# A change to a kernel

A Trainium2 kernel in raw Bass. Each change is traced through the code before it is run; then its result is given, and at the end why.

## The inputs

From the reference program:

~~~python
D_MODEL = 2048
BATCH = 1
SEQ = 256
DEPTH = 1
N_BRANCH = 4
BRANCH_W = D_MODEL // N_BRANCH
NSA_HEADS = 8
NSA_KV_GROUPS = 2
NSA_HEAD_DIM = BRANCH_W // NSA_HEADS
CMP_LEN = 32
CMP_STRIDE = 16
SLC_BLOCK = 64
SLC_TOP_N = 16
WIN = 512
Q_BLOCK = 128
S5_GROUP = 16
S5_GROUPS = BRANCH_W // S5_GROUP
S5_STATE = 64
POOL_WINDOWS = (2, 4, 8, 16)
POOL_GROUPS = len(POOL_WINDOWS)
POOL_GROUP = BRANCH_W // POOL_GROUPS
RET_HEADS = 4
RET_HEAD_DIM = BRANCH_W // RET_HEADS
RET_CHUNK = 128
D_FF = 4 * D_MODEL
PLE_DIM = 256
NORM_EPS = 1e-6
NEG_INF = -1e30
FORCE_BONUS = 1e4
NSA_Q_COLS = NSA_HEADS * NSA_HEAD_DIM
NSA_KV_COLS = 6 * NSA_KV_GROUPS * NSA_HEAD_DIM
NSA_GATE_COLS = 3 * NSA_HEADS
SPLIT_SIZES = (NSA_Q_COLS, NSA_KV_COLS, NSA_GATE_COLS, BRANCH_W, BRANCH_W,
               BRANCH_W, BRANCH_W, BRANCH_W, BRANCH_W, N_BRANCH * D_MODEL)
IN_COLS = sum(SPLIT_SIZES)
kernel_name = "hybrid_nsa_s5_pool_retention_block"
~~~

The reference program's inputs, by name, type and shape:

~~~text
x: float32 [1, 256, 2048]
p: float32 [1, 1, 256, 256]
g_mix: float32 [1, 2048]
w_in: float32 [1, 2048, 12568]
w_cmp_k: float32 [1, 32, 64, 64]
w_cmp_v: float32 [1, 32, 64, 64]
s5_a_re: float32 [1, 32, 64]
s5_a_im: float32 [1, 32, 64]
s5_log_dt: float32 [1, 32]
s5_b_re: float32 [1, 32, 64, 16]
s5_b_im: float32 [1, 32, 64, 16]
s5_c_re: float32 [1, 32, 16, 64]
s5_c_im: float32 [1, 32, 16, 64]
s5_d: float32 [1, 512]
s5_w_glu: float32 [1, 512, 1024]
pool_w: float32 [1, 4, 128, 128]
pool_scale: float32 [1, 512]
w_branch: float32 [1, 4, 512, 2048]
w_out: float32 [1, 2048, 2048]
g_mlp: float32 [1, 2048]
w_mlp_up: float32 [1, 2048, 8192]
w_mlp_down: float32 [1, 8192, 2048]
w_ple_gate: float32 [1, 2048, 2048]
w_ple_proj: float32 [1, 256, 2048]
g_final: float32 [2048]
~~~

## The kernel

This version passes the check below. Parts that the changes do not touch are left out, as marked.

~~~python
import math
from contextlib import ExitStack
import numpy as np
import concourse.bass as bass
from concourse import mybir
F32 = mybir.dt.float32
F32R = mybir.dt.float32r
ALU = mybir.AluOpType
ACT = mybir.ActivationFunctionType
AX_X = mybir.AxisListType.X
P = 128
D = 2048
S = 256
TT = S // P
KT = D // P
CW = 512
TK = 2
NCH = D // CW
TPU = KT // TK
BW = D // 4
NH, NG, DH = 8, 2, 64
R = NH // NG
NCMP = (S - 32) // 16 + 1
CP = 32
RH, RD = 4, 128
SG, SN, SC = 32, 64, 16
ST = SG * SN // P
TH = P
EPS = 1e-6
NEG = -1e30
FF = 4 * D
NFG = FF // D
PD = 256
# ... lines 34 to 42 left out
ZS = RG0 + BW
NZ = -(-ZS // CW)
ZLAST = ZS - (NZ - 1) * CW
U_MG = NZ
U_GP = U_MG + 4 * NCH
U_BR = U_GP + 1
U_WO = U_BR + NCH
U_FF = U_WO + NCH
U_PG = U_FF + NFG * 2 * NCH
U_END = U_PG + NCH
TILES = U_END * TPU
T_MG = U_MG * TPU
G_MG = NZ
G_GP = G_MG + 4 * NCH
G_BR = G_GP + 2 + NCH
G_WO = G_BR + 4 * NCH
G_FF = G_WO + NCH
G_PG = G_FF + NFG * 2 * NCH
TP_RET, TP_GLU, TP_M = 0, 1, 2
TP_H = TP_M + NCH
TP_FF = TP_H + NCH
TP_P = TP_FF + NFG * NCH
RING = 4
AHEAD = RING - 1
LOADED = 7
A_BAND, A_POOL, A_QTR, A_KTR, A_CS, A_PCT = 2, 4, 7, 8, 9, 13
A_HEAD = [14 + 4 * i for i in range(NH)]
A_RTR = A_HEAD[-1] + 5
A_RS = [A_RTR + 2 + i for i in range(RH)]
A_U5 = A_RS[-1] + 2
A_RQUAD = A_U5 + 2
A_S5 = [A_RQUAD + 1 + 15 * i for i in range(4)]
A_END = 4 * NCH * TPU
def hybrid_layer(nc, a, out):
    ctx = ExitStack()
    with ctx:
        offset = [-(-nc.sbuf_base // 32) * 32]
        names = [0]
        def at(off, shape, dt=F32):
            names[0] += 1
            return nc.alloc_sbuf_tensor_at(f"sb{names[0]}", [P, *shape], dt, offset=off).ap()
        def size(shape):
            return 4 * int(np.prod(shape))
        class Region:
            def __init__(self, off, nbytes):
                self.off, self.end = off, off + nbytes
            def __call__(self, *shape, dt=F32):
                off, self.off = self.off, -(-(self.off + size(shape)) // 32) * 32
                assert self.off <= self.end, (self.off, self.end)
                return at(off, shape, dt)
        def region(nbytes):
            off = offset[0]
            offset[0] += nbytes
            return off, nbytes
        KB = 1024
        always = Region(*region(54 * KB))
# ... lines 99 to 105 left out
        ident = always(P)
        g_mix = always(KT)
        g_mlp = always(KT)
        s5_d = always(4)
        rstd = always(3, TT)
        ssq = always(3, TT)
        p_raw = always(TK, S)
        s5p = always(3, ST)
        small = always(40, ST)
        r = Region(*ra)
        u_hi, u_lo = r(KT, S, dt=F32R), r(KT, S, dt=F32R)
# ... lines 117 to 127 left out
        xin = r(TT, D)
        xt = r(KT, S)
# ... lines 130 to 138 left out
        w_cmp = m(32, P)
# ... lines 140 to 144 left out
        band = m(4, 2, S)
        w_pool = m(4, P)
        pool_s = m(4)
# ... lines 148 to 184 left out
        pp = r(TT, D)
# ... lines 186 to 189 left out
        pgate = at(rb[0], [4, TT * CW])
        g_fin = at(rc[0], [D])
        psum = [ctx.enter_context(nc.psum_tensor(f"ps{i}", [P, 2 * CW], F32)) for i in range(4)]
        acc = psum[:2]
        aux = psum[2:]
        def sem(name):
            return ctx.enter_context(nc.semaphore(name))
# ... lines 197 to 200 left out
        grp_free = sem("grp_free")
        tp_in = sem("tp_in")
        tp_hi = sem("tp_hi")
        tp_lo = sem("tp_lo")
        x_in = sem("x_in")
        xt_in = [sem(f"xt_in{i}") for i in range(4)]
        x_lo = sem("x_lo")
        x_hi = sem("x_hi")
        p_in = sem("p_in")
        const_in = sem("const_in")
        pool_in = sem("pool_in")
        cmp_in = sem("cmp_in")
# ... lines 213 to 215 left out
        fin_in = sem("fin_in")
        s5_in = sem("s5_in")
        rot_in = sem("rot_in")
        gate_out = [sem(f"gate_out{i}") for i in range(2)]
        gate_in = [sem(f"gate_in{i}") for i in range(4)]
        gate_used = sem("gate_used")
        out_sem = sem("out_stored")
        ssq_done = sem("ssq_done")
        var_done = sem("var_done")
        std_done = sem("std_done")
        rstd_done = sem("rstd_done")
        pt_in = sem("pt_in")
        pt_hi = sem("pt_hi")
        pt_lo = sem("pt_lo")
        dve = sem("dve_step")
        pl = sem("pool_step")
        z_dve = sem("z_dve")
        sg = {n: sem(n) for n in (
            "pool_band pool_copied pool_mixed pool_hi pool_lo "
            "cmp_tr cmp_copied cmp_sum cmp_sb xg_tr xg_sb kc_tr kc_sb q_tr q_sb k_tr k_sb "
# ... lines 236 to 238 left out
            "s5_dt s5_arg s5_exp s5_th s5_sin tab_done u5_tr u5_sb bu_done bu_used sh_done c_done y5_done y5_gelu y5_hi y5_lo "
            "glu_sig glu_done relu_done sq_done pg_sig merged_done br_tmp").split()}
        C = CW
        def tile_source(t_unit, kind, i, j):
            rows = slice(j * TK * P, (j + 1) * TK * P)
            return {
                "z": lambda: a["w_in"][rows, bass.ds(i * C, C)] if not isinstance(i, int)
                else a["w_in"][rows, i * C:(i + 1) * C],
            }[kind]().rearrange("(k p) n -> p k n", p=P)
        def cols(w, r0, c0, width=C):
            rows = slice(r0, r0 + TK * P) if isinstance(r0, int) else bass.ds(r0, TK * P)
            cs = slice(c0, c0 + width) if isinstance(c0, int) else bass.ds(c0, width)
            return w[rows, cs].rearrange("(k p) n -> p k n", p=P)
        def load_tile(sp, u, j, src, width=C):
            if not isinstance(u, int) or u * TPU + j >= RING:
                sp.wait_ge(lo_done, u * TPU + (j - RING + 1))
            s = j % RING
            sp.dma_start(raw[:, s, :].rearrange("p (k n) -> p k n", k=TK)[:, :, 0:width], src)\
                .then_inc(raw_in[s], 16)
        def split_hi(act, u, j):
            if isinstance(u, int) and u * TPU + j >= TILES:
                return
            act.wait_ge(raw_in[j % RING], u * (16 * TPU // RING) + 16 * (j // RING + 1))
            if not isinstance(u, int) or u * TPU + j >= RING:
                act.wait_ge(tile_used, u * TPU + (j - RING + 1))
            act.activation(whi[:, j % RING, :], raw[:, j % RING, :], ACT.Copy).then_inc(hi_done, 1)
        def split_lo(eng, u, j):
            if isinstance(u, int) and u * TPU + j >= TILES:
                return
            eng.wait_ge(hi_done, u * TPU + (j + 1))
            eng.tensor_tensor(wlo[:, j % RING, :], raw[:, j % RING, :], whi[:, j % RING, :].bitcast(F32),
                              ALU.subtract).then_inc(lo_done, 1)
        def products(pe, u, j, g, par, x_hi, x_lo, kt, first, last, width=C):
# ... lines 272 to 287 left out
        def group_ready(eng, u, j):
            eng.wait_ge(tile_used, u * TPU + (j + 1))
        def quad_in(pe, n, par, src):
            if not isinstance(n, int) or n >= 2:
                pe.wait_ge(tp_lo, n - 1)
            for k in range(4):
                for tt in range(TT):
                    mm = pe.transpose(aux[par][:, k * S + tt * P:k * S + (tt + 1) * P], src(k, tt), ident[:, :])
            mm.then_inc(tp_in, 1)
        def quad_hi(act, n, par, dst, scale=None):
            act.wait_ge(tp_in, n + 1)
            if scale is None:
                act.activation(dst.rearrange("p k t -> p (k t)"), aux[par][:, :], ACT.Copy).then_inc(tp_hi, 1)
                return
            for k in range(4):
                i = act.activation(dst[:, k, :], aux[par][:, k * S:(k + 1) * S], ACT.Copy, scale=scale[:, k:k + 1])
            i.then_inc(tp_hi, 1)
        def quad_lo(v, n, par, dst, hi, scale=None):
            v.wait_ge(tp_hi, n + 1)
            if scale is None:
                v.tensor_tensor(dst.rearrange("p k t -> p (k t)"), aux[par][:, :],
                                hi.rearrange("p k t -> p (k t)").bitcast(F32), ALU.subtract).then_inc(tp_lo, 1)
                return
            for k in range(4):
                i = v.scalar_tensor_tensor(out=dst[:, k, :], in0=aux[par][:, k * S:(k + 1) * S],
                                           scalar=scale[:, k:k + 1], in1=hi[:, k, :].bitcast(F32),
                                           op0=ALU.mult, op1=ALU.subtract)
            i.then_inc(tp_lo, 1)
        def features(x, tt, k):
            return x[:, tt, k * P:(k + 1) * P]
        def interleaved(step):
            at_tile = [0]
            def until(n):
                while at_tile[0] < min(n, A_END):
                    step(at_tile[0])
                    at_tile[0] += 1
            return until
        gate_mem = nc.dram_tensor("gate_mem", (4 * NCH, P, TT * CW), F32, kind="Internal").ap()
        block = ctx.enter_context(nc.Block())
        @block.sync
        def _(sp):
            sp.dma_start(ident[:, :], a["ident"]).then_inc(const_in, 16)
            sp.dma_start(g_mix[:, :], a["g_mix"]).then_inc(const_in, 16)
            sp.dma_start(g_mlp[:, :], a["g_mlp"]).then_inc(const_in, 16)
            sp.dma_start(s5p[:, :, :], a["s5p"]).then_inc(const_in, 16)
            sp.dma_start(s5_d[:, :], a["s5_d"]).then_inc(const_in, 16)
            for i in range(4):
                sp.dma_start(xt[:, 4 * i:4 * i + 4, :], a["xt"][4 * i * P:4 * (i + 1) * P, :]
                             .rearrange("(k p) t -> p k t", p=P)).then_inc(xt_in[i], 16)
            for i in range(NZ):
                width = C if i < NZ - 1 else ZLAST
                for j in range(TPU):
                    load_tile(sp, i, j, cols(a["w_mix"], j * TK * P, i * C, width), width)
                    if i == 0 and j == 3:
                        sp.dma_start(xin[:, :, :], a["x"].rearrange("(t p) d -> p t d", p=P)).then_inc(x_in, 16)
                        sp.dma_start(p_raw[:, :, :], a["pt"].rearrange("(k p) t -> p k t", p=P)).then_inc(p_in, 16)
            sp.wait_ge(x_lo, 8)
            sp.wait_ge(ssq_done, TT)
            sp.dma_start(band[:, :, :, :], a["band"]).then_inc(pool_in, 16)
            sp.dma_start(w_pool[:, :, :], a["w_pool"].rearrange("g c d -> c g d")).then_inc(pool_in, 16)
            sp.dma_start(pool_s[:, :], a["pool_scale"]).then_inc(pool_in, 16)
            sp.dma_start(w_cmp[:, :, :], a["w_cmp"]).then_inc(cmp_in, 16)
            def gate_tile(t):
                i, j = t // TPU, t % TPU
                load_tile(sp, U_MG + i, j, cols(a["w_in"], j * TK * P, ZS + (i % 4) * D + (i // 4) * C))
                if j == LOADED and i:
                    gate_store(i - 1)
            def gate_store(i):
                sp.wait_ge(grp_free, 2 * (G_MG + i + 1))
                sp.dma_start(gate_mem[i], gstage[:, i % 2, :]).then_inc(gate_out[i % 2], 16)
            until = interleaved(gate_tile)
# ... lines 359 to 377 left out
            def gate_load(n, b):
                sp.dma_start(gates[:, b, :], gate_mem[4 * n + b]).then_inc(gate_in[b], 16)
# ... lines 380 to 396 left out
            with sp.Fori(0, NFG) as g:
# ... lines 398 to 400 left out
                for n in range(NCH):
                    for j in range(TPU):
                        load_tile(sp, g * (2 * NCH) + (U_FF + NCH + n), j,
                                  cols(a["w_down"], g * D + j * TK * P, n * C))
            sp.dma_start(g_fin[:, :], a["g_final"]).then_inc(fin_in, 16)
            for n in range(NCH):
                for j in range(TPU):
                    load_tile(sp, U_PG + n, j, cols(a["w_pg"], j * TK * P, n * C))
            sp.wait_ge(z_dve, 1)
            sp.dma_start(out.rearrange("(t p) d -> p t d", p=P), h[:, :, :]).then_inc(out_sem, 16)
            sp.wait_ge(out_sem, 16)
        @block.tensor
        def _(pe):
            pe.wait_ge(const_in, 80)
            for i in range(NZ):
                width = C if i < NZ - 1 else ZLAST
                for j in range(TPU):
                    if i == 0:
                        pe.wait_ge(x_lo, j + 1)
                    products(pe, i, j, i, i % 2, u_hi, u_lo, j * TK, j == 0, j == TPU - 1, width)
            def hidden_in(k):
                pe.wait_ge(grp_free, 2 * (G_WO + k + 1))
                quad_in(pe, TP_H + k, (TP_H + k) % 2, lambda kk, tt: features(h, tt, 4 * k + kk))
            def last_in(k):
                pe.wait_ge(grp_free, 2 * (G_PG - NCH + k + 1))
                quad_in(pe, TP_P + k, (TP_P + k) % 2, lambda kk, tt: features(h, tt, 4 * k + kk))
            def gate_tile(t):
                i, j = t // TPU, t % TPU
                products(pe, U_MG + i, j, G_MG + i, (G_MG + i) % 2, u_hi, u_lo, j * TK, j == 0, j == TPU - 1)
            until = interleaved(gate_tile)
            until(A_BAND)
            pe.wait_ge(grp_free, 2 * NZ)
            pe.wait_ge(pool_in, 48)
            for g in range(4):
                pe.matmul(aux[0][:, g * S:(g + 1) * S], z[:, 0, PL0 + g * P:PL0 + (g + 1) * P],
                          band[:, g, 0, :], start=True, stop=False)
# ... lines 437 to 448 left out
            mm.then_inc(sg["pool_mixed"], 1)
            pe.wait_ge(cmp_in, 16)
            pe.wait_ge(sg["cmp_copied"], 1)
            o = aux[1][:, C:C + NG * NCMP].rearrange("p (g n) -> p g n", g=NG)
# ... lines 453 to 487 left out
            def scores(hd):
                lo = DH * (hd % 2)
                if hd >= 1:
                    pe.wait_ge(sg["sc_exp"], 4 * hd)
                for tt in (1, 0):
                    for i in range(2):
                        n = (tt + 1) * P
                        o = (0 if tt else C) + i * n
                        mm = pe.matmul(aux[0][:, o:o + n], q_t[lo:lo + DH, hd // 2, tt * P:(tt + 1) * P],
                                       k_t[lo:lo + DH, i, 0:n], start=True, stop=True)
                mm.then_inc(sg["sc_done"], 1)
# ... lines 499 to 553 left out
            def ret_scores(hd):
                if hd >= 2:
                    pe.wait_ge(sg["rs_dec"], hd - 1)
                b = (hd % 2) * C
                pe.matmul(aux[0][:, b:b + S], rk_t[:, hd, 0:P], rq_t[:, hd, :], start=True, stop=True)
                pe.matmul(aux[0][:, b + S:b + 3 * P], rk_t[:, hd, P:S], rq_t[:, hd, P:S],
                          start=True, stop=True).then_inc(sg["rs_done"], 1)
# ... lines 561 to 599 left out
            def s5_outputs(n):
                q, hf = n // TT, n % TT
                if hf == 0 and q >= 2:
                    pe.wait_ge(sg["y5_done"], q - 1)
                pe.wait_ge(sg["sh_done"], n + 1)
                for i in range(4):
                    o = aux[1][32 * i:32 * i + 32, (q % 2) * C + hf * P:(q % 2) * C + (hf + 1) * P]
                    pe.matmul(o, s5_c[:, 0, 4 * q + i, :], vr[:, i, :], start=True, stop=False)
                    mm = pe.matmul(o, s5_c[:, 1, 4 * q + i, :], vi[:, i, :], start=False, stop=True)
                mm.then_inc(sg["c_done"], 1)
# ... lines 610 to 628 left out
            def merged_in(n):
                pe.wait_ge(sg["merged_done"], n + 1)
                quad_in(pe, TP_M + n, n % 2, lambda k, tt: merged[:, tt * C + k * P:tt * C + (k + 1) * P])
# ... lines 632 to 649 left out
            def mlp_group(g, first, final):
                for n in range(2 * NCH):
                    up = n < NCH
                    for j in range(TPU):
                        if first and n == 0 and j in (0, TPU - 2):
                            pe.wait_ge(tp_lo, TP_H + (NCH if j else NCH - 1))
                        if n == NCH and j in (0, TPU - 2):
                            pe.wait_ge(tp_lo, g * NCH + (TP_FF + (NCH if j else NCH - 1)))
                        products(pe, g * (2 * NCH) + (U_FF + n), j, g * (2 * NCH) + (G_FF + n), (G_FF + n) % 2,
                                 v_hi if up else f_hi, v_lo if up else f_lo, j * TK, j == 0, j == TPU - 1)
                        if first and n == 0 and j == 3:
                            hidden_in(NCH - 1)
                        if j == 3 and 1 <= n <= NCH:
                            pe.wait_ge(sg["sq_done"], g * NCH + n)
                            rl = relu[(n - 1) % 2]
                            quad_in(pe, g * NCH + (TP_FF + n - 1), (TP_FF + n - 1) % 2,
                                    lambda k, tt: rl[:, tt * C + k * P:tt * C + (k + 1) * P])
                        if final and j == 3 and n > NCH:
                            last_in(n - NCH - 1)
# ... lines 669 to 672 left out
            for n in range(NCH):
                for j in range(TPU):
                    g = G_PG + n
                    if n == 0 and j in (0, TPU - 2):
                        pe.wait_ge(tp_lo, TP_P + (NCH if j else NCH - 1))
                    products(pe, U_PG + n, j, g, g % 2, v_hi, v_lo, j * TK, j == 0, j == TPU - 1)
                    if n == 0 and j == 3:
                        last_in(NCH - 1)
        @block.scalar
        def _(act):
            act.wait_ge(const_in, 80)
            for k in range(KT):
                if k % 4 == 0:
                    act.wait_ge(xt_in[k // 4], 16)
                i = act.activation(u_hi[:, k, :], xt[:, k, :], ACT.Copy, scale=g_mix[:, k:k + 1])
                if k % TK == TK - 1:
                    i.then_inc(x_hi, 1)
            for j in range(AHEAD):
                split_hi(act, 0, j)
            act.wait_ge(x_in, 16)
            for tt in range(TT):
                act.activation(xsq[:, tt, :], xin[:, tt, :], ACT.Square, accum_out=ssq[:, 0, tt:tt + 1])\
                    .then_inc(ssq_done, 1)
            act.wait_ge(var_done, 1)
            act.activation(rstd[:, 0, :], ssq[:, 0, :], ACT.Sqrt).then_inc(std_done, 1)
            act.wait_ge(rstd_done, 1)
            for i in range(NZ):
                for j in range(TPU):
                    split_hi(act, i, j + AHEAD)
                group_ready(act, i, TPU - 1)
                width = C if i < NZ - 1 else ZLAST
                act.activation(z[:, 0, i * C:i * C + width], acc[i % 2][:, 0:width], ACT.Copy,
                               scale=rstd[:, 0, 0:1]).then_inc(grp_free, 1)
                if i == 1:
                    act.activation(small[:, 0, :], s5p[:, 2, :], ACT.Exp).then_inc(sg["s5_dt"], 1)
                if i == 2:
                    act.wait_ge(sg["s5_arg"], 1)
                    act.activation(small[:, 2, :], small[:, 1, :], ACT.Exp).then_inc(sg["s5_exp"], 1)
# ... lines 711 to 714 left out
            def gate_tile(t):
                i, j = t // TPU, t % TPU
                split_hi(act, U_MG + i, j + AHEAD)
                if j == TPU - 1:
                    group_ready(act, U_MG + i, j)
                    if i >= 2:
                        act.wait_ge(gate_out[i % 2], 16 * (i // 2))
                    for tt in range(TT):
                        act.activation(gstage[:, i % 2, tt * C:(tt + 1) * C],
                                       acc[(G_MG + i) % 2][:, tt * C:(tt + 1) * C],
                                       ACT.Sigmoid, scale=rstd[:, 0, tt:tt + 1]).then_inc(grp_free, 1)
# ... lines 726 to 805 left out
            def merged_hi(n):
                quad_hi(act, TP_M + n, n % 2, m_hi[:, 4 * n:4 * n + 4, :])
            def hidden_hi(k):
                quad_hi(act, TP_H + k, (TP_H + k) % 2, v_hi[:, 4 * k:4 * k + 4, :], g_mlp[:, 4 * k:4 * k + 4])
            def last_hi(k):
                quad_hi(act, TP_P + k, (TP_P + k) % 2, v_hi[:, 4 * k:4 * k + 4, :])
# ... lines 812 to 823 left out
            def mlp_group(g, first, final):
                for n in range(2 * NCH):
                    u = g * (2 * NCH) + (U_FF + n)
                    for j in range(TPU):
                        split_hi(act, u, j + AHEAD)
                        if j == 4 and 1 <= n <= NCH:
                            quad_hi(act, g * NCH + (TP_FF + n - 1), (TP_FF + n - 1) % 2, f_hi[:, 4 * n - 4:4 * n, :])
                        if first and n == 0 and j == 4:
                            hidden_hi(NCH - 1)
                            for tt in range(TT):
                                if tt:
                                    act.wait_ge(ssq_done, TT + tt)
                                act.activation(junk[:, :], h[:, tt, :], ACT.Square, accum_out=ssq[:, 1, tt:tt + 1])\
                                    .then_inc(ssq_done, 1)
                        if first and n == 0 and j == TPU - 1:
                            act.wait_ge(var_done, 2)
                            act.activation(rstd[:, 1, :], ssq[:, 1, :], ACT.Sqrt).then_inc(std_done, 1)
                            act.wait_ge(rstd_done, 2)
                        if final and j == 4 and n > NCH:
                            last_hi(n - NCH - 1)
                    if n < NCH:
                        group_ready(act, u, TPU - 1)
                        for tt in range(TT):
                            act.activation(relu[n % 2][:, tt * C:(tt + 1) * C],
                                           acc[(G_FF + n) % 2][:, tt * C:(tt + 1) * C], ACT.Relu,
                                           scale=rstd[:, 1, tt:tt + 1]).then_inc(grp_free, 1)
            mlp_group(0, True, False)
            with act.Fori(1, NFG - 1) as g:
                mlp_group(g, False, False)
            mlp_group(NFG - 1, False, True)
            for n in range(NCH):
                for j in range(TPU):
                    split_hi(act, U_PG + n, j + AHEAD)
                    if n == 0 and j == 4:
                        last_hi(NCH - 1)
                group_ready(act, U_PG + n, TPU - 1)
                act.activation(pgate[:, n, :], acc[(G_PG + n) % 2][:, :], ACT.Sigmoid).then_inc(grp_free, 2)
            for tt in range(TT):
                act.wait_ge(sg["pg_sig"], 1)
                act.activation(pp[:, tt, :], h[:, tt, :], ACT.Square, accum_out=ssq[:, 2, tt:tt + 1])\
                    .then_inc(ssq_done, 1)
            act.wait_ge(var_done, 3)
            act.activation(rstd[:, 2, :], ssq[:, 2, :], ACT.Sqrt).then_inc(std_done, 1)
        @block.gpsimd
        def _(gp):
            gp.wait_ge(lo_done, T_MG)
            with gp.Fori(0, 4 * NCH) as i:
                for j in range(TPU):
                    split_lo(gp, i + U_MG, j)
        @block.vector
        def _(v):
            done = [0]
            def link(ins):
                done[0] += 1
                ins.then_inc(dve, 1)
                v.wait_ge(dve, done[0])
            def inv_std(n, count):
                v.wait_ge(ssq_done, TT * (n + 1))
                v.tensor_scalar(ssq[:, n, :], ssq[:, n, :], 1.0 / count, EPS, ALU.mult, ALU.add).then_inc(var_done, 1)
                v.wait_ge(std_done, n + 1)
                v.reciprocal(rstd[:, n, :], rstd[:, n, :]).then_inc(rstd_done, 1)
            sm = lambda i: small[:, i, :]
            def s5_angles():
                v.wait_ge(sg["s5_dt"], 1)
                v.tensor_tensor(sm(1), s5p[:, 0, :], sm(0), ALU.mult).then_inc(sg["s5_arg"], 1)
                link(v.tensor_tensor(sm(3), s5p[:, 1, :], sm(0), ALU.mult))
                magic = 1.5 * 2.0 ** 23
                link(v.tensor_scalar(sm(4), sm(3), 1.0 / (2 * math.pi), magic, ALU.mult, ALU.add))
                link(v.tensor_scalar(sm(4), sm(4), -magic, None, ALU.add))
                p1 = 6.28125
                p2 = math.floor((2 * math.pi - p1) * 2 ** 20) / 2 ** 20
                p3 = 2 * math.pi - p1 - p2
                src = 3
                for part in (p1, p2, p3):
                    link(v.scalar_tensor_tensor(out=sm(5), in0=sm(4), scalar=-part, in1=sm(src), op0=ALU.mult, op1=ALU.add))
                    src = 5
                top = float(np.nextafter(np.float32(math.pi), np.float32(0)))
                link(v.tensor_scalar(sm(6), sm(5), top, -top, ALU.min, ALU.max))
                link(v.tensor_scalar(sm(7), sm(6), -1.0, None, ALU.mult))
                link(v.tensor_tensor(sm(7), sm(6), sm(7), ALU.max))
                v.tensor_scalar(sm(7), sm(7), -1.0, math.pi / 2, ALU.mult, ALU.add).then_inc(sg["s5_th"], 1)
            def s5_coefficients():
                v.wait_ge(sg["s5_sin"], 2)
                v.wait_ge(sg["s5_exp"], 1)
                link(v.tensor_tensor(sm(10), sm(2), sm(9), ALU.mult))
                link(v.tensor_scalar(sm(10), sm(10), -1.0, None, ALU.add))
                link(v.tensor_tensor(sm(11), sm(2), sm(8), ALU.mult))
                link(v.tensor_tensor(sm(12), s5p[:, 0, :], s5p[:, 0, :], ALU.mult))
                link(v.tensor_tensor(sm(13), s5p[:, 1, :], s5p[:, 1, :], ALU.mult))
                link(v.tensor_tensor(sm(14), sm(12), sm(13), ALU.add))
                link(v.reciprocal(sm(14), sm(14)))
                link(v.tensor_tensor(sm(12), sm(10), s5p[:, 0, :], ALU.mult))
                link(v.tensor_tensor(sm(13), sm(11), s5p[:, 1, :], ALU.mult))
                link(v.tensor_tensor(sm(12), sm(12), sm(13), ALU.add))
                link(v.tensor_tensor(sm(15), sm(12), sm(14), ALU.mult))
                link(v.tensor_tensor(sm(12), sm(11), s5p[:, 0, :], ALU.mult))
                link(v.tensor_tensor(sm(13), sm(10), s5p[:, 1, :], ALU.mult))
                link(v.tensor_tensor(sm(12), sm(12), sm(13), ALU.subtract))
                link(v.tensor_tensor(sm(16), sm(12), sm(14), ALU.mult))
                link(v.tensor_copy(sm(20), sm(9)))
                link(v.tensor_copy(sm(21), sm(8)))
                for k in range(6):
                    c0, s0, c1, s1 = (20 + 2 * k + i for i in range(4))
                    link(v.tensor_tensor(sm(12), sm(c0), sm(c0), ALU.mult))
                    link(v.tensor_tensor(sm(13), sm(s0), sm(s0), ALU.mult))
                    link(v.tensor_tensor(sm(c1), sm(12), sm(13), ALU.subtract))
                    link(v.tensor_tensor(sm(12), sm(c0), sm(s0), ALU.mult))
                    link(v.tensor_scalar(sm(s1), sm(12), 2.0, None, ALU.mult))
            for k in range(KT):
                if k % TK == 0:
                    v.wait_ge(x_hi, k // TK + 1)
                i = v.scalar_tensor_tensor(out=u_lo[:, k, :], in0=xt[:, k, :], scalar=g_mix[:, k:k + 1],
                                           in1=u_hi[:, k, :].bitcast(F32), op0=ALU.mult, op1=ALU.subtract)
                if k % TK == TK - 1:
                    i.then_inc(x_lo, 1)
            for j in range(AHEAD):
                split_lo(v, 0, j)
            inv_std(0, D)
            v.wait_ge(rstd_done, 1)
            for i in range(NZ):
                for j in range(TPU):
                    if i * TPU + j + AHEAD < NZ * TPU:
                        split_lo(v, i, j + AHEAD)
                group_ready(v, i, TPU - 1)
                width = C if i < NZ - 1 else ZLAST
                v.tensor_scalar(z[:, 1, i * C:i * C + width], acc[i % 2][:, C:C + width], rstd[:, 0, 1:2], None,
                                ALU.mult).then_inc(grp_free, 1)
                if i == 1:
                    s5_angles()
                if i == 4:
                    s5_coefficients()
            v.wait_ge(sg["pool_hi"], 4)
            for g in range(4):
                i = v.scalar_tensor_tensor(out=o_lo[:, 8 + g, :], in0=aux[0][:, g * S:(g + 1) * S],
# ... lines 958 to 979 left out
            def bc_mask(which, tt):
                return cmask[:, which, tt:tt + 1, :].to_broadcast([P, NH, CP])
# ... lines 982 to 1158 left out
            def merged_lo(n):
                quad_lo(v, TP_M + n, n % 2, m_lo[:, 4 * n:4 * n + 4, :], m_hi[:, 4 * n:4 * n + 4, :])
            def hidden_lo(k):
                quad_lo(v, TP_H + k, (TP_H + k) % 2, v_lo[:, 4 * k:4 * k + 4, :], v_hi[:, 4 * k:4 * k + 4, :],
                        g_mlp[:, 4 * k:4 * k + 4])
            def last_lo(k):
                quad_lo(v, TP_P + k, (TP_P + k) % 2, v_lo[:, 4 * k:4 * k + 4, :], v_hi[:, 4 * k:4 * k + 4, :])
# ... lines 1166 to 1187 left out
            def add_residual(n, par):
                hc = h[:, :, n * C:(n + 1) * C]
                v.tensor_tensor(hc, acc[par][:, :].rearrange("p (t n) -> p t n", t=TT), hc, ALU.add)\
                    .then_inc(grp_free, 2)
# ... lines 1192 to 1202 left out
            def mlp_group(g, first, final):
                for n in range(2 * NCH):
                    u = g * (2 * NCH) + (U_FF + n)
                    for j in range(TPU):
                        split_lo(v, u, j + AHEAD)
                        if j == 4 and 1 <= n <= NCH:
                            quad_lo(v, g * NCH + (TP_FF + n - 1), (TP_FF + n - 1) % 2, f_lo[:, 4 * n - 4:4 * n, :],
                                    f_hi[:, 4 * n - 4:4 * n, :])
                        if first and n == 0 and j == 4:
                            hidden_lo(NCH - 1)
                        if first and n == 0 and j == TPU - 1:
                            inv_std(1, D)
                        if final and j == 4 and n > NCH:
                            last_lo(n - NCH - 1)
                    if n < NCH:
                        v.wait_ge(grp_free, g * (4 * NCH) + 2 * (G_FF + n + 1))
                        rl = relu[n % 2]
                        v.tensor_tensor(rl[:, :], rl[:, :], rl[:, :], ALU.mult).then_inc(sg["sq_done"], 1)
                    else:
                        group_ready(v, u, TPU - 1)
                        add_residual(n - NCH, (G_FF + n) % 2)
            mlp_group(0, True, False)
            with v.Fori(1, NFG - 1) as g:
                mlp_group(g, False, False)
            mlp_group(NFG - 1, False, True)
            for n in range(NCH):
                for j in range(TPU):
                    split_lo(v, U_PG + n, j + AHEAD)
                    if n == 0 and j == 4:
                        last_lo(NCH - 1)
                v.wait_ge(grp_free, 2 * (G_PG + n + 1))
                ga = pgate[:, n, :].rearrange("p (t n) -> p t n", t=TT)
                hc = h[:, :, n * C:(n + 1) * C]
                link(v.tensor_tensor(ga, ga, pp[:, :, n * C:(n + 1) * C], ALU.mult))
                link(v.tensor_tensor(hc, hc, ga, ALU.add))
            v.sem_inc(sg["pg_sig"], 1)
            inv_std(2, D)
            v.wait_ge(rstd_done, 3)
            v.wait_ge(fin_in, 16)
            for tt in range(TT):
                i = v.scalar_tensor_tensor(out=h[:, tt, :], in0=h[:, tt, :], scalar=rstd[:, 2, tt:tt + 1],
                                           in1=g_fin[:, :], op0=ALU.mult, op1=ALU.mult)
            i.then_inc(z_dve, 1)
def band_matrix():
    t = np.arange(S)
    out = np.zeros((S, 4, S), np.float32)
    for g, w in enumerate((2, 4, 8, 16)):
        inside = (t[None, :] >= t[:, None]) & (t[None, :] < t[:, None] + w)
        out[:, g] = inside / np.minimum(t + 1, w)[None, :] - (t[None, :] == t[:, None])
    return np.ascontiguousarray(out.reshape(TT, P, 4, S).transpose(1, 2, 0, 3))
def rotation():
    angle = np.repeat(1.0 / 10000.0 ** np.linspace(0.0, 1.0, RD // 2), 2)
    angle = np.arange(S)[:, None] * angle[None, :]
    sign = np.where(np.arange(RD) % 2 == 0, -1.0, 1.0)
    both = np.stack([np.cos(angle), np.sin(angle) * sign]).reshape(2, TT, P, RD)
    return np.ascontiguousarray(both.transpose(2, 0, 1, 3).astype(np.float32))
def decays():
    gamma = 1.0 - 2.0 ** (-5.0 - np.arange(RH))
    rel = np.arange(S)[None, :] - np.arange(P)[:, None]
    d = np.where(rel >= 0, gamma[:, None, None] ** np.maximum(rel, 0), 0.0) * RD ** -0.5
    d = np.concatenate([d, d[:, :, :P]], axis=2)
    return np.ascontiguousarray(d.transpose(1, 0, 2).astype(np.float32))
def compressed_mask():
    t, n = np.arange(S)[:, None], np.arange(CP)[None, :]
    seen = (n < NCMP) & (16 * n + 31 <= t)
    both = np.stack([np.where(seen, 0.0, NEG), seen.astype(np.float64)]).reshape(2, TT, P, CP)
    return np.ascontiguousarray(both.transpose(2, 0, 1, 3).astype(np.float32))
def kernel(x, p, g_mix, w_in, w_cmp_k, w_cmp_v, s5_a_re, s5_a_im, s5_log_dt, s5_b_re, s5_b_im,
# ... lines 1271 to 1276 left out
    def by_partition(v):
        return np.ascontiguousarray(np.asarray(v).reshape(-1, P).T)
    def states(v):
        return np.asarray(v)[0].reshape(ST, P).T
    w_cmp = np.zeros((P, 32, P), f32)
# ... lines 1282 to 1296 left out
    w_in = np.asarray(w_in)[0]
# ... lines 1298 to 1314 left out
    aps = {k[3:]: nc.dram_tensor(k, v.shape, mybir.dt.from_np(v.dtype), kind="ExternalInput").ap()
           for k, v in arrays.items()}
    out = nc.dram_tensor("out", (S, D), F32, kind="ExternalOutput").ap()
# ... lines 1318 to 1321 left out
~~~

## The check

Each version is built for the chip and then run in the instruction-level simulator with its race detector on. The run must end, and the outputs must be finite and agree with the reference within bounds. A version can fail by a data race, a semaphore race, a deadlock, NaN or inf, wrong values, a read of memory that it has not written, or a refusal by the build. The simulator fills memory that was never written with NaN and refuses most reads of bytes that still belong to an earlier tile.

## Change 1, to the kernel above

~~~diff
--- before.py
+++ after.py
@@ -109,6 +109,7 @@
         s5_d = always(4)
         rstd = always(3, TT)
         ssq = always(3, TT)
+        ssq_last = always(TT, NCH)
         p_raw = always(TK, S)
         s5p = always(3, ST)
         small = always(40, ST)
@@ -204,6 +205,7 @@
         tp_lo = sem("tp_lo")
         x_in = sem("x_in")
         xt_in = [sem(f"xt_in{i}") for i in range(4)]
+        g_in = sem("g_in")
         x_lo = sem("x_lo")
         x_hi = sem("x_hi")
         p_in = sem("p_in")
@@ -219,17 +221,20 @@
         gate_out = [sem(f"gate_out{i}") for i in range(2)]
         gate_in = [sem(f"gate_in{i}") for i in range(4)]
         gate_used = sem("gate_used")
+        h_done = sem("h_done")
+        h_weighted = sem("h_weighted")
+        last_ssq = sem("last_ssq")
+        out_dve = sem("out_dve")
+        out_act = sem("out_act")
         out_sem = sem("out_stored")
         ssq_done = sem("ssq_done")
         var_done = sem("var_done")
         std_done = sem("std_done")
         rstd_done = sem("rstd_done")
-        pt_in = sem("pt_in")
         pt_hi = sem("pt_hi")
         pt_lo = sem("pt_lo")
         dve = sem("dve_step")
         pl = sem("pool_step")
-        z_dve = sem("z_dve")
         sg = {n: sem(n) for n in (
             "pool_band pool_copied pool_mixed pool_hi pool_lo "
             "cmp_tr cmp_copied cmp_sum cmp_sb xg_tr xg_sb kc_tr kc_sb q_tr q_sb k_tr k_sb "
@@ -239,12 +244,6 @@
             "s5_dt s5_arg s5_exp s5_th s5_sin tab_done u5_tr u5_sb bu_done bu_used sh_done c_done y5_done y5_gelu y5_hi y5_lo "
             "glu_sig glu_done relu_done sq_done pg_sig merged_done br_tmp").split()}
         C = CW
-        def tile_source(t_unit, kind, i, j):
-            rows = slice(j * TK * P, (j + 1) * TK * P)
-            return {
-                "z": lambda: a["w_in"][rows, bass.ds(i * C, C)] if not isinstance(i, int)
-                else a["w_in"][rows, i * C:(i + 1) * C],
-            }[kind]().rearrange("(k p) n -> p k n", p=P)
         def cols(w, r0, c0, width=C):
             rows = slice(r0, r0 + TK * P) if isinstance(r0, int) else bass.ds(r0, TK * P)
             cs = slice(c0, c0 + width) if isinstance(c0, int) else bass.ds(c0, width)
@@ -326,27 +325,30 @@
         block = ctx.enter_context(nc.Block())
         @block.sync
         def _(sp):
-            sp.dma_start(ident[:, :], a["ident"]).then_inc(const_in, 16)
-            sp.dma_start(g_mix[:, :], a["g_mix"]).then_inc(const_in, 16)
-            sp.dma_start(g_mlp[:, :], a["g_mlp"]).then_inc(const_in, 16)
-            sp.dma_start(s5p[:, :, :], a["s5p"]).then_inc(const_in, 16)
-            sp.dma_start(s5_d[:, :], a["s5_d"]).then_inc(const_in, 16)
-            for i in range(4):
-                sp.dma_start(xt[:, 4 * i:4 * i + 4, :], a["xt"][4 * i * P:4 * (i + 1) * P, :]
-                             .rearrange("(k p) t -> p k t", p=P)).then_inc(xt_in[i], 16)
+            sp.dma_start(g_mix[:, :], a["g_mix"]).then_inc(g_in, 16)
             for i in range(NZ):
                 width = C if i < NZ - 1 else ZLAST
                 for j in range(TPU):
+                    if i == 0:
+                        sp.dma_start(xt[:, TK * j:TK * (j + 1), :], cols(a["xt"], j * TK * P, 0, S))\
+                            .then_inc(xt_in[j % 4], 16)
                     load_tile(sp, i, j, cols(a["w_mix"], j * TK * P, i * C, width), width)
-                    if i == 0 and j == 3:
-                        sp.dma_start(xin[:, :, :], a["x"].rearrange("(t p) d -> p t d", p=P)).then_inc(x_in, 16)
-                        sp.dma_start(p_raw[:, :, :], a["pt"].rearrange("(k p) t -> p k t", p=P)).then_inc(p_in, 16)
-            sp.wait_ge(x_lo, 8)
-            sp.wait_ge(ssq_done, TT)
-            sp.dma_start(band[:, :, :, :], a["band"]).then_inc(pool_in, 16)
-            sp.dma_start(w_pool[:, :, :], a["w_pool"].rearrange("g c d -> c g d")).then_inc(pool_in, 16)
-            sp.dma_start(pool_s[:, :], a["pool_scale"]).then_inc(pool_in, 16)
-            sp.dma_start(w_cmp[:, :, :], a["w_cmp"]).then_inc(cmp_in, 16)
+                if i == 0:
+                    sp.dma_start(xin[:, :, :], a["x"].rearrange("(t p) d -> p t d", p=P)).then_inc(x_in, 16)
+                    sp.dma_start(s5p[:, :, :], a["s5p"]).then_inc(const_in, 16)
+                    sp.dma_start(ident[:, :], a["ident"]).then_inc(const_in, 16)
+                    sp.dma_start(g_mlp[:, :], a["g_mlp"]).then_inc(const_in, 16)
+                    sp.dma_start(s5_d[:, :], a["s5_d"]).then_inc(const_in, 16)
+                    sp.dma_start(p_raw[:, :, :], a["pt"].rearrange("(k p) t -> p k t", p=P)).then_inc(p_in, 16)
+                if i == 3:
+                    sp.wait_ge(x_lo, TPU)
+                    sp.wait_ge(ssq_done, TT)
+                    sp.dma_start(w_cmp[:, :, :], a["w_cmp"]).then_inc(cmp_in, 16)
+                    sp.dma_start(pool_s[:, :], a["pool_scale"]).then_inc(pool_in, 16)
+                if i == 4:
+                    sp.dma_start(band[:, :, :, :], a["band"]).then_inc(pool_in, 16)
+                if i == 5:
+                    sp.dma_start(w_pool[:, :, :], a["w_pool"].rearrange("g c d -> c g d")).then_inc(pool_in, 16)
             def gate_tile(t):
                 i, j = t // TPU, t % TPU
                 load_tile(sp, U_MG + i, j, cols(a["w_in"], j * TK * P, ZS + (i % 4) * D + (i // 4) * C))
@@ -406,12 +408,14 @@
             for n in range(NCH):
                 for j in range(TPU):
                     load_tile(sp, U_PG + n, j, cols(a["w_pg"], j * TK * P, n * C))
-            sp.wait_ge(z_dve, 1)
-            sp.dma_start(out.rearrange("(t p) d -> p t d", p=P), h[:, :, :]).then_inc(out_sem, 16)
-            sp.wait_ge(out_sem, 16)
+            for n in range(NCH):
+                for tt in range(TT):
+                    sp.wait_ge((out_dve, out_act)[tt], n + 1)
+                    sp.dma_start(out[tt * P:(tt + 1) * P, n * C:(n + 1) * C], h[:, tt, n * C:(n + 1) * C])\
+                        .then_inc(out_sem, 16)
+            sp.wait_ge(out_sem, 16 * TT * NCH)
         @block.tensor
         def _(pe):
-            pe.wait_ge(const_in, 80)
             for i in range(NZ):
                 width = C if i < NZ - 1 else ZLAST
                 for j in range(TPU):
@@ -430,6 +434,7 @@
             until = interleaved(gate_tile)
             until(A_BAND)
             pe.wait_ge(grp_free, 2 * NZ)
+            pe.wait_ge(const_in, 64)
             pe.wait_ge(pool_in, 48)
             for g in range(4):
                 pe.matmul(aux[0][:, g * S:(g + 1) * S], z[:, 0, PL0 + g * P:PL0 + (g + 1) * P],
@@ -680,14 +685,14 @@
                         last_in(NCH - 1)
         @block.scalar
         def _(act):
-            act.wait_ge(const_in, 80)
-            for k in range(KT):
-                if k % 4 == 0:
-                    act.wait_ge(xt_in[k // 4], 16)
-                i = act.activation(u_hi[:, k, :], xt[:, k, :], ACT.Copy, scale=g_mix[:, k:k + 1])
-                if k % TK == TK - 1:
-                    i.then_inc(x_hi, 1)
-            for j in range(AHEAD):
+            act.wait_ge(g_in, 16)
+            def x_high(j):
+                act.wait_ge(xt_in[j % 4], 16 * (j // 4 + 1))
+                for k in range(TK * j, TK * (j + 1)):
+                    i = act.activation(u_hi[:, k, :], xt[:, k, :], ACT.Copy, scale=g_mix[:, k:k + 1])
+                i.then_inc(x_hi, 1)
+            for j in range(TPU):
+                x_high(j)
                 split_hi(act, 0, j)
             act.wait_ge(x_in, 16)
             for tt in range(TT):
@@ -698,12 +703,14 @@
             act.wait_ge(rstd_done, 1)
             for i in range(NZ):
                 for j in range(TPU):
-                    split_hi(act, i, j + AHEAD)
+                    if i or j + AHEAD >= TPU:
+                        split_hi(act, i, j + AHEAD)
                 group_ready(act, i, TPU - 1)
                 width = C if i < NZ - 1 else ZLAST
                 act.activation(z[:, 0, i * C:i * C + width], acc[i % 2][:, 0:width], ACT.Copy,
                                scale=rstd[:, 0, 0:1]).then_inc(grp_free, 1)
                 if i == 1:
+                    act.wait_ge(const_in, 64)
                     act.activation(small[:, 0, :], s5p[:, 2, :], ACT.Exp).then_inc(sg["s5_dt"], 1)
                 if i == 2:
                     act.wait_ge(sg["s5_arg"], 1)
@@ -851,19 +858,29 @@
             with act.Fori(1, NFG - 1) as g:
                 mlp_group(g, False, False)
             mlp_group(NFG - 1, False, True)
+            def last_squares(n):
+                for tt in range(TT):
+                    act.wait_ge(h_done, TT * n + tt + 1)
+                    act.activation(pp[:, tt, n * C:(n + 1) * C], h[:, tt, n * C:(n + 1) * C], ACT.Square,
+                                   accum_out=ssq_last[:, tt, n:n + 1]).then_inc(last_ssq, 1)
             for n in range(NCH):
                 for j in range(TPU):
                     split_hi(act, U_PG + n, j + AHEAD)
                     if n == 0 and j == 4:
                         last_hi(NCH - 1)
+                    if n and j == 4:
+                        last_squares(n - 1)
                 group_ready(act, U_PG + n, TPU - 1)
-                act.activation(pgate[:, n, :], acc[(G_PG + n) % 2][:, :], ACT.Sigmoid).then_inc(grp_free, 2)
-            for tt in range(TT):
-                act.wait_ge(sg["pg_sig"], 1)
-                act.activation(pp[:, tt, :], h[:, tt, :], ACT.Square, accum_out=ssq[:, 2, tt:tt + 1])\
-                    .then_inc(ssq_done, 1)
+                for tt in range(TT):
+                    act.activation(pgate[:, n, tt * C:(tt + 1) * C], acc[(G_PG + n) % 2][:, tt * C:(tt + 1) * C],
+                                   ACT.Sigmoid).then_inc(grp_free, 1)
+            last_squares(NCH - 1)
             act.wait_ge(var_done, 3)
             act.activation(rstd[:, 2, :], ssq[:, 2, :], ACT.Sqrt).then_inc(std_done, 1)
+            act.wait_ge(rstd_done, 3)
+            for n in range(NCH):
+                hc = h[:, 1, n * C:(n + 1) * C]
+                act.activation(hc, hc, ACT.Copy, scale=rstd[:, 2, 1:2]).then_inc(out_act, 1)
         @block.gpsimd
         def _(gp):
             gp.wait_ge(lo_done, T_MG)
@@ -902,7 +919,7 @@
                 link(v.tensor_scalar(sm(7), sm(6), -1.0, None, ALU.mult))
                 link(v.tensor_tensor(sm(7), sm(6), sm(7), ALU.max))
                 v.tensor_scalar(sm(7), sm(7), -1.0, math.pi / 2, ALU.mult, ALU.add).then_inc(sg["s5_th"], 1)
-            def s5_coefficients():
+            def s5_numerator():
                 v.wait_ge(sg["s5_sin"], 2)
                 v.wait_ge(sg["s5_exp"], 1)
                 link(v.tensor_tensor(sm(10), sm(2), sm(9), ALU.mult))
@@ -912,6 +929,7 @@
                 link(v.tensor_tensor(sm(13), s5p[:, 1, :], s5p[:, 1, :], ALU.mult))
                 link(v.tensor_tensor(sm(14), sm(12), sm(13), ALU.add))
                 link(v.reciprocal(sm(14), sm(14)))
+            def s5_coefficients():
                 link(v.tensor_tensor(sm(12), sm(10), s5p[:, 0, :], ALU.mult))
                 link(v.tensor_tensor(sm(13), sm(11), s5p[:, 1, :], ALU.mult))
                 link(v.tensor_tensor(sm(12), sm(12), sm(13), ALU.add))
@@ -922,36 +940,38 @@
                 link(v.tensor_tensor(sm(16), sm(12), sm(14), ALU.mult))
                 link(v.tensor_copy(sm(20), sm(9)))
                 link(v.tensor_copy(sm(21), sm(8)))
-                for k in range(6):
-                    c0, s0, c1, s1 = (20 + 2 * k + i for i in range(4))
-                    link(v.tensor_tensor(sm(12), sm(c0), sm(c0), ALU.mult))
-                    link(v.tensor_tensor(sm(13), sm(s0), sm(s0), ALU.mult))
-                    link(v.tensor_tensor(sm(c1), sm(12), sm(13), ALU.subtract))
-                    link(v.tensor_tensor(sm(12), sm(c0), sm(s0), ALU.mult))
-                    link(v.tensor_scalar(sm(s1), sm(12), 2.0, None, ALU.mult))
-            for k in range(KT):
-                if k % TK == 0:
-                    v.wait_ge(x_hi, k // TK + 1)
-                i = v.scalar_tensor_tensor(out=u_lo[:, k, :], in0=xt[:, k, :], scalar=g_mix[:, k:k + 1],
-                                           in1=u_hi[:, k, :].bitcast(F32), op0=ALU.mult, op1=ALU.subtract)
-                if k % TK == TK - 1:
-                    i.then_inc(x_lo, 1)
-            for j in range(AHEAD):
+            def s5_power(k):
+                c0, s0, c1, s1 = (20 + 2 * k + i for i in range(4))
+                link(v.tensor_tensor(sm(12), sm(c0), sm(c0), ALU.mult))
+                link(v.tensor_tensor(sm(13), sm(s0), sm(s0), ALU.mult))
+                link(v.tensor_tensor(sm(c1), sm(12), sm(13), ALU.subtract))
+                link(v.tensor_tensor(sm(12), sm(c0), sm(s0), ALU.mult))
+                link(v.tensor_scalar(sm(s1), sm(12), 2.0, None, ALU.mult))
+            for j in range(TPU):
+                v.wait_ge(x_hi, j + 1)
+                for k in range(TK * j, TK * (j + 1)):
+                    i = v.scalar_tensor_tensor(out=u_lo[:, k, :], in0=xt[:, k, :], scalar=g_mix[:, k:k + 1],
+                                               in1=u_hi[:, k, :].bitcast(F32), op0=ALU.mult, op1=ALU.subtract)
+                i.then_inc(x_lo, 1)
                 split_lo(v, 0, j)
             inv_std(0, D)
             v.wait_ge(rstd_done, 1)
             for i in range(NZ):
                 for j in range(TPU):
-                    if i * TPU + j + AHEAD < NZ * TPU:
+                    if TPU <= i * TPU + j + AHEAD < NZ * TPU:
                         split_lo(v, i, j + AHEAD)
+                    if i == 4 and j == 1:
+                        s5_numerator()
+                    if i == 4 and j == 4:
+                        s5_coefficients()
+                    if i == 5 and 1 <= j < 7:
+                        s5_power(j - 1)
                 group_ready(v, i, TPU - 1)
                 width = C if i < NZ - 1 else ZLAST
                 v.tensor_scalar(z[:, 1, i * C:i * C + width], acc[i % 2][:, C:C + width], rstd[:, 0, 1:2], None,
                                 ALU.mult).then_inc(grp_free, 1)
                 if i == 1:
                     s5_angles()
-                if i == 4:
-                    s5_coefficients()
             v.wait_ge(sg["pool_hi"], 4)
             for g in range(4):
                 i = v.scalar_tensor_tensor(out=o_lo[:, 8 + g, :], in0=aux[0][:, g * S:(g + 1) * S],
@@ -1230,19 +1250,24 @@
                     split_lo(v, U_PG + n, j + AHEAD)
                     if n == 0 and j == 4:
                         last_lo(NCH - 1)
-                v.wait_ge(grp_free, 2 * (G_PG + n + 1))
-                ga = pgate[:, n, :].rearrange("p (t n) -> p t n", t=TT)
-                hc = h[:, :, n * C:(n + 1) * C]
-                link(v.tensor_tensor(ga, ga, pp[:, :, n * C:(n + 1) * C], ALU.mult))
-                link(v.tensor_tensor(hc, hc, ga, ALU.add))
-            v.sem_inc(sg["pg_sig"], 1)
+                if n == 0:
+                    v.wait_ge(fin_in, 16)
+                for tt in range(TT):
+                    v.wait_ge(grp_free, 2 * (G_PG + n) + tt + 1)
+                    ga = pgate[:, n, tt * C:(tt + 1) * C]
+                    hc = h[:, tt, n * C:(n + 1) * C]
+                    link(v.tensor_tensor(ga, ga, pp[:, tt, n * C:(n + 1) * C], ALU.mult))
+                    v.tensor_tensor(hc, hc, ga, ALU.add).then_inc(h_done, 1)
+                for tt in range(TT):
+                    v.wait_ge(last_ssq, TT * n + tt + 1)
+                    hc = h[:, tt, n * C:(n + 1) * C]
+                    v.tensor_tensor(hc, hc, g_fin[:, n * C:(n + 1) * C], ALU.mult).then_inc(h_weighted, 1)
+            v.tensor_reduce(ssq[:, 2, :], ssq_last[:, :, :], AX_X, ALU.add).then_inc(ssq_done, TT)
             inv_std(2, D)
             v.wait_ge(rstd_done, 3)
-            v.wait_ge(fin_in, 16)
-            for tt in range(TT):
-                i = v.scalar_tensor_tensor(out=h[:, tt, :], in0=h[:, tt, :], scalar=rstd[:, 2, tt:tt + 1],
-                                           in1=g_fin[:, :], op0=ALU.mult, op1=ALU.mult)
-            i.then_inc(z_dve, 1)
+            for n in range(NCH):
+                hc = h[:, 0, n * C:(n + 1) * C]
+                v.tensor_scalar(hc, hc, rstd[:, 2, 0:1], None, ALU.mult).then_inc(out_dve, 1)
 def band_matrix():
     t = np.arange(S)
     out = np.zeros((S, 4, S), np.float32)
~~~

### Trace

1. The diff in order.
 - `ssq_last = always(TT, NCH)`: 32 bytes per partition.
 - Semaphores added: `g_in`, `h_done`, `h_weighted`, `last_ssq`, `out_dve`, `out_act`. Removed: `pt_in`, `z_dve`, `tile_source`.
 - Sync: `g_mix` on `g_in`. `xt` in eight pieces on `xt_in[j % 4]`, between the tile loads. Four constants after unit 0; `band`, `w_pool`, `pool_s`, `w_cmp` in units 3 to 5. Output in eight pieces.
 - Tensor: the `const_in` wait moves to just before the band matmuls, value 64.
 - Scalar: `x_high(j)` alternates with `split_hi(act, 0, j)`. `last_squares`, per-`tt` sigmoid and the `h[:, 1]` scaling are new.
 - Vector: `u_lo` alternates with `split_lo`; the S5 work is cut up; the tail works per `tt` and per `n`.

2. Space and names. `ssq_last` adds 2*4*4 = 32 bytes to a 54 KiB region. The total cannot be formed from the printed lines, and the growth is small. Both printed uses of `z_dve` leave together. The `pg_sig` wait and its `sem_inc` leave together. No printed line uses `pt_in`.

3. Constants. Four DMAs now increment `const_in`: `s5p`, `ident`, `g_mlp`, `s5_d`, total 64. Scalar waits for 64 before reading `s5p`, and vector reads `s5p` after `s5_dt`. The tensor engine waits for 64 before the band section. Each printed wait asks for the full total, so no partial count matters. Any `const_in` wait in left-out lines is not judged.

4. The `xt` loads. The writer is `sp.dma_start(xt[:, TK * j:TK * (j + 1), :], ...).then_inc(xt_in[j % 4], 16)`. The reader is `act.wait_ge(xt_in[j % 4], 16 * (j // 4 + 1))`. For j=0 the piece uses `xt_in[0]` and the wait is 16. For j=4 the piece uses `xt_in[0]` and the wait is 32.
 Question: is piece 4 issued only after scalar's wait for 16 has passed? Sync's order is xt0, tile 0, xt1, tile 1, xt2, tile 2, xt3, tile 3, xt4, tile 4. `load_tile` waits only when `u * TPU + j >= RING`, which is false for tiles 0 to 3. The first wait is `lo_done >= 1`, inside `load_tile` for tile 4, after xt4 has been issued. Nothing separates xt0 and xt4: both can be in flight with 16 increments each on `xt_in[0]`.

5. Could queue order save step 4? The Trainium skill's page on DMA says completion is not FIFO per issuing engine. It also says that two DMAs in flight sharing one semaphore let a wait pass on a mixture of increments, and asks for one semaphore per in-flight slot. So `xt_in[0] >= 16` can be met with part of xt0 missing and part of xt4 counted. Scalar would then read `xt[:, 0:2, :]` unordered with its write.

6. The later pieces. xt5 is issued after `lo_done >= 1`. That count follows `hi_done` 1, which scalar raises in `split_hi(act, 0, 0)`, before `x_high(1)` waits on `xt_in[1]`. So xt5 is not ordered after the wait for 16 on `xt_in[1]` either. xt6 follows `lo_done >= 2`, before `x_high(2)`, and is exposed the same way; xt7 with `lo_done >= 3` likewise. In the old code each `xt_in` had a single DMA. The `raw_in` slots stay sound: tile 4 waits for `lo_done >= 1`, which follows scalar's wait on slot 0.

7. Startup progress. Scalar's `split_hi(act, 0, 4)` waits for `tile_used >= 1`. Tile 0 has its `x_lo` and `lo_done` from vector's first trip. Vector trip j needs `x_hi` j+1 and `hi_done` j+1, both raised by scalar trip j. No cycle appears here. The main loops skip tiles 3 to 7 of unit 0 through `if i or j + AHEAD >= TPU` and `TPU <= ...`; j=5 resumes with tile 8. Counts stay continuous.

8. Pool and compressed-weight loads. Sync issues `w_cmp` and `pool_s` after `x_lo >= 8` and `ssq_done >= 2`. `band` and `w_pool` follow later on the same sequencer. Tensor waits for `pool_in` 48, the full total. That closes.

9. S5 work. `s5_numerator` runs at i=4, j=1 and waits for `s5_sin` 2 and `s5_exp` 1. `s5_exp` is raised after scalar's unit 2. The exact place of `s5_sin` is in left-out lines. `sm(14)` is linked before `s5_coefficients` reads it, and powers 0 to 5 run at i=5, j=1 to 6 with links.

10. Tail, vector at n=0. With u = U_PG+1, vector's last split in unit U_PG is `split_lo(v, U_PG, 10)`, tile 8u+2, so `lo_done` = 8u+3. It then waits for `last_ssq >= 1` before starting unit u. Scalar raises `last_ssq` in `last_squares(0)`, at n=1, j=4, after `split_hi(act, u, 7)`.
 Question: can that split run? It waits on `raw_in[3]` for tile 8u+7, whose load waits for `lo_done >= 8u+4`. Tile 8u+3 gets its low part only in vector's n=1, j=0, which lies behind the `last_ssq` wait. Vector waits for scalar, scalar for sync, sync for vector: a cycle on every schedule. The left-out body of `products` is not needed for it.

11. Rest of the tail. `ssq_last[:, tt, n:n+1]` is written once for each (tt, n), and vector has waited for `last_ssq` 8 before the reduction. The squares overwrite `pp` only after `h_done`, which follows the linked read of `pp`. `tensor_reduce` then `inv_std(2, D)` is ordered by `ssq_done` 6. Scalar scales `h[:, 1]` after `rstd_done` 3; the vector chain raising it follows the weighting multiplies, though the last of these carries only `h_weighted`, which nothing printed waits on. That is a further doubt, behind the cycle.

12. Weighing. Two main faults stand. The shared `xt_in` semaphores are unordered by structure at the first tiles: a wait for 16 has two DMAs that can meet it, and a race detector should report that at the kernel's start. The cycle in unit U_PG+1 is certain but lies at the end of the run. If the detector took DMAs of one queue as ordered, the stop would be the deadlock. The forecast is a semaphore race on `xt_in`, with the deadlock as runner-up.

Verdict before the run: it fails with a semaphore race (chance of passing: 3 in 100).

### Result

The version failed with a semaphore race.

~~~text
SemaphoreRace: SP (I-147) increments semaphore 112:xt_in0 from 16 to 32 and is not ordered after Activation (I-8935)'s wait for it >= 16, which can be met by SP (I-139) (incremented it to 16) and also by this update: on hardware the wait may pass after either.
~~~

## Trying a fix

Steps 4 and 6: SP's I-147 fits `xt` piece 4, I-139 piece 0, and Activation's I-8935 the wait for 16 on `xt_in0`. Pieces 5 to 7 repeat it. Each needs ordering after the matching wait. Step 10's vector, scalar and sync cycle is mended as well.

~~~diff
--- before.py
+++ after.py
@@ -331,4 +331,6 @@
                 for j in range(TPU):
                     if i == 0:
+                        if j >= 4:
+                            sp.wait_ge(x_hi, j - 3)
                         sp.dma_start(xt[:, TK * j:TK * (j + 1), :], cols(a["xt"], j * TK * P, 0, S))\
                             .then_inc(xt_in[j % 4], 16)
@@ -1246,4 +1248,9 @@
                 mlp_group(g, False, False)
             mlp_group(NFG - 1, False, True)
+            def last_weights(n):
+                for tt in range(TT):
+                    v.wait_ge(last_ssq, TT * n + tt + 1)
+                    hc = h[:, tt, n * C:(n + 1) * C]
+                    v.tensor_tensor(hc, hc, g_fin[:, n * C:(n + 1) * C], ALU.mult).then_inc(h_weighted, 1)
             for n in range(NCH):
                 for j in range(TPU):
@@ -1251,4 +1258,6 @@
                     if n == 0 and j == 4:
                         last_lo(NCH - 1)
+                    if n and j == 4:
+                        last_weights(n - 1)
                 if n == 0:
                     v.wait_ge(fin_in, 16)
@@ -1259,8 +1268,5 @@
                     link(v.tensor_tensor(ga, ga, pp[:, tt, n * C:(n + 1) * C], ALU.mult))
                     v.tensor_tensor(hc, hc, ga, ALU.add).then_inc(h_done, 1)
-                for tt in range(TT):
-                    v.wait_ge(last_ssq, TT * n + tt + 1)
-                    hc = h[:, tt, n * C:(n + 1) * C]
-                    v.tensor_tensor(hc, hc, g_fin[:, n * C:(n + 1) * C], ALU.mult).then_inc(h_weighted, 1)
+            last_weights(NCH - 1)
             v.tensor_reduce(ssq[:, 2, :], ssq_last[:, :, :], AX_X, ALU.add).then_inc(ssq_done, TT)
             inv_std(2, D)
~~~

Piece j, from 4 on, now follows `x_hi` j-3, which scalar raises after its wait on that semaphore. Pieces 0 to 3 suffice for that progress. Vector multiplies chunk n-1 only after splitting tile 7 of the next unit, so scalar can reach its squares; `last_ssq` reaches 8 before the reduction. No semaphore or space is added. The left-out `s5_sin` lines remain the main risk. Chance of passing: 80 in 100.

The patched version passed the check.

The run confirms that the patched program ends within the bounds, with no race reported; it was not run on a chip. The `x_hi` wait cures the fault on `xt_in`. It gives up issuing pieces 4 to 7 before scalar has converted the piece four earlier; eight semaphores would be another cure. No run tested the patch without the move of the weighting multiplies, so the need for that hunk rests on the count in step 10. The multiplies for chunks 0 to 2 now come later in vector's order.

## Why change 1 failed

The deciding rule: an increment that a wait did not count is safe when it is ordered after the wait, or after the increments that the wait counted; here it is ordered after neither. The message says as much of a wait that two updates can meet, and the Trainium skill's DMA page asks for one semaphore per in-flight slot. Before the change each `xt_in` had a single DMA, so its full count could come from nowhere else.

A chip could be harmed too. By that page each participating engine adds its own increments, so a mixture from both pieces can reach 16 while part of piece 0 has not landed, and `x_high(0)` would read stale `xt`. That was not run.

The trace in hindsight. The forecast was right. Step 4 decided it, by listing sync's issue order and finding no wait between pieces 0 and 4; step 5 gave the DMA rule. The result settles the question left in step 12, whether the checker takes DMAs of one queue as ordered on this semaphore: it does not. Step 6's exposure of the later pieces was not reported separately. The cycle in step 10 recounts correctly: `lo_done` stops at 8u+3 while the load of tile 8u+7 needs 8u+4. No run reached it unmended; the patched version moves the `last_ssq` waits behind the split of tile 8u+7, which breaks the cycle by the same count. The doubt in step 11 drew no report: the patched version still has no printed wait on `h_weighted`, and it passed. Step 9 left the place of `s5_sin` to left-out lines, and the patched version ran to the end with them as they are.

To carry over. When one load is cut into more DMAs than there are semaphores and the index wraps, check that each reuse is issued only after the consumer's wait for the earlier count has passed, or after all the increments which that wait counts have arrived. A later tile's ring wait does not give that order if it comes after the reused DMA or rests on a step the consumer takes before its own wait.
